# A change to a kernel

A Trainium2 kernel in raw Bass. Each change is traced through the code before it is run; then its result is given, and at the end why.

## The inputs

From the reference program:

~~~python
D_MODEL = 1024
BATCH = 1
SEQ = 256
DEPTH = 1
HEAD_DIM = 64
DSA_HEADS = 16
DSA_KV_DIM = 64
IDX_HEADS = 8
IDX_DIM = 32
DSA_TOPK = 256
NSA_HEADS = 16
NSA_KV_HEADS = 2
NSA_GROUP = NSA_HEADS // NSA_KV_HEADS
CMP_BLOCK = 32
CMP_STRIDE = 16
SEL_BLOCK = 64
SEL_TOPN = 4
WINDOW = 512
SSD_INNER = 2 * D_MODEL
SSD_HEAD_DIM = 64
SSD_HEADS = SSD_INNER // SSD_HEAD_DIM
SSD_GROUPS = 4
SSD_HPG = SSD_HEADS // SSD_GROUPS
SSD_STATE = 128
SSD_CONV_DIM = SSD_INNER + 2 * SSD_GROUPS * SSD_STATE
CONV_WIDTH = 4
SSD_CHUNK = 128
D_FF = 4 * D_MODEL
Q_BLOCK = 128
EPS = 1e-6
NEG = -1e30
IN_SPLITS = (DSA_HEADS * HEAD_DIM, DSA_KV_DIM, DSA_KV_DIM, IDX_HEADS * IDX_DIM, IDX_DIM, IDX_HEADS,
             NSA_HEADS * HEAD_DIM, 6 * NSA_KV_HEADS * HEAD_DIM, 3 * NSA_HEADS,
             SSD_INNER, SSD_CONV_DIM, SSD_HEADS, 3 * D_MODEL)
D_IN = sum(IN_SPLITS)
DEPTH_2 = 2
EPS_RMS = 1e-6
EPS_LN = 1e-5
W_CONV = D_MODEL
CONV_K = 31
W_POOL = D_MODEL
POOL_WINDOWS = (2, 4, 8, 16)
def setup_inputs(seed=0):
    out = dict(first_inputs(seed))
    for name, value in second_inputs(seed + 1).items():
        if name != "x":
            out[name + "_2"] = value
    return out
def setup_inputs(seed=0):
    import zlib
    import numpy as np
    out = dict(_drawn_inputs(seed))
    spreads = {}
    factors = {'dsa_q_norm': 8.0,
     'dsa_k_norm': 8.0,
     'nsa_q_norm': 8.0,
     'nsa_k_norm': 8.0,
     'nsa_cmp_pos': 8.0,
     'ssd_conv_b': 3.809,
     'ssd_d': 6.833,
     'ssd_norm_g': 5.202,
     'norm2_g': 3.207,
     'norm_even_2': 7.798,
     'conv_a_b_2': 61.642,
     'ln_a_g_2': 64.0,
     'ln_a_b_2': 64.0,
     'pool_b_2': 31.372,
     'pool_scale_2': 2.826,
     'norm_odd_2': 39.04,
     'conv_c_b_2': 36.08,
     'b_rg_2': 195.674,
     'b_ig_2': 64.0,
     'final_norm_2': 23.088}
    for name, (base, spread) in spreads.items():
        noise = np.random.default_rng([zlib.crc32(name.encode()), seed]).standard_normal(out[name].shape)
        drawn = base * np.exp(spread * noise) if base else spread * noise
        out[name] = jnp.asarray(drawn.astype(out[name].dtype))
    for name, factor in factors.items():
        out[name] = (out[name] * factor).astype(out[name].dtype)
    return out
~~~

## The kernel

This version passes the check below. Parts that the changes do not touch are left out, as marked.

~~~python
from contextlib import ExitStack
import concourse.bass as bass
from concourse import mybir
F32 = mybir.dt.float32
F32R = mybir.dt.float32r
ALU = mybir.AluOpType
ACT = mybir.ActivationFunctionType
AX = mybir.AxisListType
P = 128
S = 256
NT = S // P
D = 1024
KD = D // P
HD = 64
NEG = -1e30
MARK = -3e38
TOPK = 64
SCALE = HD ** -0.5
N_CMP = 15
SSD_H = 32
FFC = 4 * D // P
LRU_H = 12
CONV_K = 31
WINDOWS = (2, 4, 8, 16)
RING = 5
HIS = 3
AHEAD = 2
TOK = 408
TOK_IW, TOK_NG, TOK_DT, TOK_DV, TOK_VS, TOK_VW = 0, 8, 56, 88, 152, 280
COLUMNS = [("norm1", 8), ("dq_g", 1), ("dk_g", 1), ("nq_g", 1), ("nk_g", 3), ("cmp_pos", 64),
           ("ssd_cw", 96), ("ssd_cb", 24), ("ssd_d", 16), ("ssd_g", 16), ("norm2", 8),
           ("even_g", 8), ("even_cw", 248), ("even_cb", 8), ("ln_g", 8), ("ln_b", 8), ("pool_b", 8),
           ("pool_s", 8), ("odd_g", 8), ("odd_cw", 48), ("odd_cb", 12), ("b_rg", 12), ("b_ig", 12),
           ("lam", 12), ("final_g", 8)]
AT, _n = {}, 0
for _name, _w in COLUMNS:
    AT[_name] = _n
    _n += _w
NCOLS = _n
PHASES = [("iq", 2, 8), ("ik", 1, 8), ("dk", 1, 8), ("kc", 1, 8), ("vc", 1, 8), ("ks", 1, 8), ("kw", 1, 8),
          ("dq", 8, 8), ("nq", 8, 8), ("xbc", 24, 8), ("sz", 16, 8), ("mg", 24, 8),
          ("br_dsa", 8, 8), ("br_nsa", 8, 8), ("br_ssd", 8, 16), ("w_out", 8, 8),
          ("ff1", 32, 8), ("ff2", 8, 32), ("val_glu", 16, 8), ("b_val", 8, 8), ("b_gate", 8, 8),
          ("a_gate", 8, 8), ("pool", 8, 2), ("even_yb", 8, 8), ("even_ya", 8, 8), ("xr", 12, 8), ("gate", 12, 8),
          ("rg_ig", 24, 1), ("odd_out", 8, 12)]
ON_VECTOR = {"br_dsa", "br_nsa", "br_ssd", "w_out", "ff2", "even_yb", "even_ya", "odd_out"}
PLAIN = {"br_dsa", "br_nsa", "b_val", "pool", "rg_ig"}
XT, HH, HL, DQ, NQ, SZ, XB, MGA, MGB, XD = 0, 8, 16, 24, 32, 40, 56, 80, 88, 96
KCP, DK, KC, VC, KS, KW = 40, 44, 45, 46, 47, 48
WTOK, HF0 = 56, 69
WCMP = 80
RL, IDX = 96, 100
IQ, IKZ = 112, 114
XW, HST = 112, 116
HF = 116
FFH, FFL, FFR, FFS = 24, 56, 88, 92
UB, VA, TA, AC, GA, GB, BV, DP, YA, YB, YAL, YBL, SQ = 24, 33, 41, 49, 57, 65, 73, 82, 90, 98, 106, 33, 114
XC, U2, TI, GG, LA, R2, W1, LYH, LYL = 24, 36, 48, 60, 72, 84, 96, 36, 72
ARENA = 124
def schedule():
    out = []
    jobs = {name: [("job", name, i) for i in range(n)] for name, n, _ in PHASES}
    out += [("norm", 0)] + [("split", "h0", c) for c in range(8)] + [("tok", 0), ("tok", 1)]
    for name in ("iq", "ik", "dk", "kc", "vc", "ks", "kw"):
        out += jobs[name]
        if name == "ik":
            out.append(("softplus",))
    out += [("acum",), ("cmp_in",), ("cmp_mm",)]
    out += [("qsq", 0), ("qsq", 1), ("qap", 0), ("qsq", 2), ("qap", 1), ("qsq", 3), ("qap", 2), ("qap", 3)]
    for n, job in enumerate(jobs["dq"] + jobs["nq"]):
        out.append(job)
        if n >= 1:
            out.append(("qm", n - 1))
        if n % 2 == 1:
            out.append(("idx", n // 2))
        if n in (9, 15):
            out.append(("select", n // 15))
    out += [("qm", 15), ("qroot",), ("vcmp",)]
    soft = []
    for i in range(48 + 4):
        group = []
        for stage, lag in (("sA", 0), ("sE", 1), ("sR", 2), ("sB", 3), ("sC", 4)):
            if 0 <= i - lag < 48:
                group.append((stage, i - lag))
        group += {2: [("pA", 0)], 5: [("pB", 0)], 8: [("pA", 1)], 11: [("pB", 1)]}.get(i, [])
        soft.append(group)
    prep = [[("btr",)], [("xtr", 0)], [("xtr", 1)], [("st", 0)], [("xtr", 2)], [("st", 1)], [("xtr", 3)],
            [("st", 2)], [("xtr", 4)], [("st", 3)], [("xtr", 5)], [("xtr", 6)], [("xtr", 7)],
            [("cbt", 0)], [("cbt", 1)]]
    quads = []
    for i in range(16 + 3):
        group = []
        for stage, lag in (("uA", 0), ("uE", 1), ("uB", 3)):
            if 0 <= i - lag < 16:
                group.append((stage, i - lag))
        quads.append(group)
    filler = soft + prep + quads
    mg = jobs["mg"]
    wide = jobs["xbc"] + jobs["sz"] + mg[0:8] + jobs["br_dsa"] + mg[8:16] + jobs["br_nsa"] + mg[16:24]
    at = 0
    for n, job in enumerate(wide):
        if n == 24:
            out += [("xconv", 23), ("xsilu", 22), ("xsilu", 23)]
        out.append(job)
        want = (n + 1) * len(filler) // (len(wide) - 2)
        while at < min(want, len(filler)):
            out += filler[at]
            at += 1
        if job[1] == "xbc":
            if job[2] >= 1:
                out.append(("xconv", job[2] - 1))
            if job[2] >= 2:
                out.append(("xsilu", job[2] - 2))
    out += sum(filler[at:], [])
    out += [("ynorm",)] + [("split", "y", c) for c in range(16)]
    for c in range(8):
        out += [jobs["br_ssd"][c], ("split", "mix", c)]
    out += jobs["w_out"] + [("norm", 1)] + [("split", "h1", c) for c in range(8)]
    for j in range(34):
        if j < 32:
            out.append(jobs["ff1"][j])
        if 1 <= j < 33:
            out.append(("ffsq", j - 1))
        if j >= 2:
            out.append(("split", "ff", j - 2))
    out += jobs["ff2"]
    out += [("norm", 2)] + [("split", "h2", c) for c in range(8)] + [("pads",)]
    pool, a_gate, even_yb = jobs["pool"], jobs["a_gate"], jobs["even_yb"]
    val_glu, b_val = jobs["val_glu"], jobs["b_val"]
    first = val_glu[0:4]
    for i in range(8):
        first += [b_val[i]] + val_glu[4 + 12 * i // 8:4 + 12 * (i + 1) // 8]
    conv, columns = 0, 0
    for job in first + jobs["b_gate"] + pool[0:4] + a_gate[0:4] + pool[4:8] + a_gate[4:8]:
        out.append(job)
        columns += {"pool": 2, "b_val": 10}.get(job[1], 8)
        while conv < min(32, (columns - 24) // 10):
            out.append(("econv", conv))
            conv += 1
        if job[1] == "b_val":
            out.append(("winsum", job[2]))
        elif job[1] == "pool":
            out.append(("split", "yb", job[2]))
    out += [("econv", n) for n in range(conv, 32)]
    out += [("ln",)] + even_yb[0:3] + [("lnv",)] + even_yb[3:5]
    for c in range(8):
        out += ([even_yb[5 + c // 2]] if c in (0, 2, 4) else []) + [("lnout", c), ("split", "ya", c)]
    out += jobs["even_ya"]
    out += [("norm", 3)] + [("split", "h3", c) for c in range(8)]
    xr, rg_ig = jobs["xr"], jobs["rg_ig"]
    for j in range(12):
        out.append(xr[j])
        if j >= 1:
            out.append(("oconv", j - 1))
        if j in (6, 10):
            out += rg_ig[8 * (j // 4 - 1):8 * (j // 4)]
            out += [("lru", h) for h in range(j // 4 * 4 - 4, j // 4 * 4 - 2)]
        if j in (8,):
            out += [("lru", 2), ("lru", 3)]
    out += [("oconv", 11)] + rg_ig[16:24] + [("lru", h) for h in range(6, 12)]
    for j in range(12):
        out.append(jobs["gate"][j])
        if j == 3:
            out += [("uroot", h) for h in range(12)]
        if j >= 4:
            out.append(("scan", j - 4))
        if j >= 5:
            out.append(("scanout", j - 5))
    for h in range(8, 12):
        out += [("scan", h), ("scanout", h - 1)]
    out += [("scanout", 11)] + [("split", "ly", c) for c in range(12)]
    out += jobs["odd_out"] + [("norm", 4), ("store",)]
    at, splits = 0, {}
    order = [s for s in out if s[0] == "job"]
    starts = []
    for s in order:
        starts += [s] * {name: k for name, _, k in PHASES}[s[1]]
    units = len(starts) // 8
    for u in range(units):
        if starts[8 * u][1] not in PLAIN:
            splits.setdefault(("norm", 0) if u < AHEAD else starts[8 * (u - AHEAD)], []).append(("wsplit", u))
    final = []
    for s in out:
        final += splits.get(s, []) + [s]
    out = final
    assert len(set(out)) == len(out)
    return out
def psum_tenants(steps):
    turns = {"proj": [], "score": [], "turn": [], "pv": [], "mean": []}
    where = {}
    def add(group, key, readers):
        where[key] = (group, len(turns[group]))
        turns[group].append(readers)
    for s in steps:
        k = s[0]
        if k == "job":
            add("proj", s, "D" if s[1] in ON_VECTOR else "A")
        elif k in ("tok", "cmp_mm", "idx", "cbt", "st"):
            add("score", s, "A")
        elif k in ("sA", "pA"):
            add("score", s, "D")
        elif k == "qm":
            if s[1] == 0:
                add("mean", ("qroot",), "A")
        elif k == "uA":
            add("score", s, "AD" if s[1] >= 8 else "D")
        elif k in ("vcmp", "pB", "sB", "btr"):
            add("turn", s, "A")
        elif k == "xtr":
            add("turn", s, "D")
        elif k == "sC" and (s[1] < 16 or s[1] % 2 == 1):
            add("pv", s, "A")
        elif k == "uB":
            add("pv", s, "D")
        elif k in ("norm", "qsq", "acum", "ynorm"):
            add("mean", s, "A")
        elif k == "ln":
            add("mean", s, "A")
        elif k == "lnv":
            add("mean", s, "A")
    return where, turns
def program(nc, x_t, w_stream, w_tok, w_cmp, cols, rows, out):
    steps = schedule()
    where, turns = psum_tenants(steps)
    slots = {"proj": 3, "score": 2, "turn": 1, "pv": 1, "mean": 1}
    blocks, first = {}, {}
    at = 0
    order = [s for s in steps if s[0] == "job"]
    for s in order:
        n = next(k for name, _, k in PHASES if name == s[1])
        first[s], blocks[s] = at, n
        at += n
    n_units = at // 8
    assert at % 8 == 0 and w_stream.shape[0] == n_units
    milestone, used, filled_at = 0, {}, {}
    for s in order:
        for b in range(first[s], first[s] + blocks[s]):
            if b % 8 == 7 or b == first[s] + blocks[s] - 1:
                milestone += 1
            if b % 8 == 7:
                used[b // 8] = milestone
        filled_at[s] = milestone
    with ExitStack() as ctx:
        def sb(name, shape):
            return ctx.enter_context(nc.sbuf_tensor(name, shape, F32))
        def psum(name, shape):
            return ctx.enter_context(nc.psum_tensor(name, shape, F32))
        sems = {}
        def sem(name):
            if name not in sems:
                sems[name] = ctx.enter_context(nc.semaphore(name))
            return sems[name]
        def under(name, shape, back):
            return nc.alloc_sbuf_tensor_at(name, shape, F32R, offset=nc.sbuf_base - back)
        arena = sb("arena", [P, ARENA, S])
        arena_r = [under(f"arena_r{c}", [P, 4, S], (ARENA - c) * S * 4) for c in range(0, ARENA, 4)]
        ring = sb("ring", [P, RING, 8, P])
        ring_lo = under("ring_lo", [P, RING, 8, P], RING * 8 * P * 4)
        ring_hi = ctx.enter_context(nc.sbuf_tensor("ring_hi", [P, HIS, 8, P], F32R))
        par = sb("par", [P, NCOLS])
        row = sb("row", [P, 2 * SSD_H])
        tok = sb("tok", [P, NT, TOK])
        sbuf_s = sb("sbuf_s", [P, 4, 512])
        sbuf_t = sb("sbuf_t", [P, 2, 512])
        raw = sb("raw", [P, 3, 3 + S])
        th = sb("th", [P, 3, S])
        sqb = sb("sqb", [P, 2, S])
        root = sb("root", [P, 2, S])
        rinv = sb("rinv", [P, S])
        kk_d = sb("kk_d", [P, 2, S])
        kk_s = sb("kk_s", [P, 2, 2, S])
        kk_w = sb("kk_w", [P, 2, 2, S])
        kk_c = sb("kk_c", [P, 2, 2, 32])
        kcr = sb("kcr", [P, 2, 2, 32])
        vcl = sb("vcl", [P, 4, P])
        pc = arena[:, RL:RL + 2, :].rearrange("p c s -> p (c s)").rearrange("p (h n) -> p h n", n=32)
        ec = arena[:, RL + 2, :].rearrange("p (h n) -> p h n", n=16)
        rq = sb("rq", [P, 64])
        pct = arena[:, IQ:IQ + 4, :].rearrange("p (t c) s -> p t (c s)", t=NT)
        bmt = kk_d[:, :, :].rearrange("p a s -> p (a s)").rearrange("p (g n) -> p g n", g=4)
        cbt = kk_s[:, :, :, :].rearrange("p t a s -> p t (a s)")
        caus = sb("caus", [P, NT, S])
        jneg = sb("jneg", [P, P])
        dmask = arena[:, IDX + 2:IDX + 4, :]
        ident = sb("ident", [P, P])
        ones = sb("ones", [P, P])
# ... lines 287 to 313 left out
        def A(c, n=1):
            return arena[:, c, :] if n == 1 else arena[:, c:c + n, :]
        def R(c):
            return arena_r[c // 4][:, c % 4, :]
        def flat(c, n):
            return arena[:, c:c + n, :].rearrange("p c s -> p (c s)")
# ... lines 320 to 327 left out
        def col(name, i=0):
            return par[:, AT[name] + i:AT[name] + i + 1]
        def slot(key):
            g, n = where[key]
            return bank[g][n % slots[g]][:, 0:256 if g == "mean" else 512]
        def turn(key):
            return where[key][1]
        def readers_done(eng, key):
            g, n = where[key]
            prev = n - slots[g]
            if prev >= 0:
                for e in turns[g][prev]:
                    eng.wait_ge(read[g, e], sum(e in r for r in turns[g][:prev + 1]))
        def was_read(eng, key, reader="A"):
            g, n = where[key]
            eng.wait_ge(read[g, reader], sum(reader in r for r in turns[g][:n + 1]))
        parts = {"y": (lambda c: A(SZ + c), lambda c: R(XB + c), lambda c: R(XD + c), "yf_ready", "P"),
                 "mix": (lambda c: A(MGA + c), lambda c: R(HH + c), lambda c: R(HL + c), "mixf_ready", "P"),
                 "ff": (lambda c: A(FFS + c % 4), lambda c: R(FFH + c), lambda c: R(FFL + c), "ffs_ready", "D"),
                 "ya": (lambda c: A(SQ + c), lambda c: R(YA + c), lambda c: R(YAL + c), "yaf_ready", "P"),
                 "yb": (lambda c: A(GB + c), lambda c: R(YB + c), lambda c: R(YBL + c), "ybf_ready", "P"),
                 "ly": (lambda c: A(GG + c), lambda c: R(LYH + c), lambda c: R(LYL + c), "lyf_ready", "P")}
# ... lines 350 to 353 left out
        def source_count(tag, c):
            return c + 1 + (8 * int(tag[1]) if tag[0] == "h" else 0)
        split_units = [s[1] for s in steps if s[0] == "wsplit"]
        hi_slot = {u: n % HIS for n, u in enumerate(split_units)}
        hi_before = {u: split_units[n - HIS] if n >= HIS else None for n, u in enumerate(split_units)}
        hi_turn = {u: n + 1 for n, u in enumerate(split_units)}
        unit_of = {}
        for s in order:
            for b in range(first[s], first[s] + blocks[s]):
                unit_of.setdefault(b // 8, s[1])
        def on_gpsimd(u):
            if unit_of[u] in ("val_glu", "b_gate", "a_gate", "even_yb", "xr", "gate"):
                return True
            if unit_of[u] in ("xbc",):
                return hi_turn[u] % 3 > 0
            return hi_turn[u] % 2 == 0
# ... lines 370 to 373 left out
        def remainder(eng, u):
            eng.wait_ge(sem("w_hi_ready"), hi_turn[u])
            return eng.tensor_tensor(ring_lo[:, u % RING, :, :].rearrange("p k n -> p (k n)"),
                                     ring[:, u % RING, :, :].rearrange("p k n -> p (k n)"),
                                     ring_hi[:, hi_slot[u], :, :].rearrange("p k n -> p (k n)").bitcast(F32),
                                     ALU.subtract)
        def part_remainder(eng, tag, c):
            src, hi, lo, _, _ = parts[tag]
            eng.wait_ge(sem(f"hi_{tag}"), c + 1)
            return eng.tensor_tensor(lo(c), src(c), hi(c).bitcast(F32), ALU.subtract)
        qn = [(A(DK), S, 52), (A(KS), S, 54), (A(KW), S, 55),
              (kcr[:, 0, :, :].rearrange("p g n -> p (g n)"), 64, 53)]
        def soft(i):
            if i < 16:
                return i // 8, i % 8, kk_d[:, :, :], DQ, dmask, TOK_DV, None
            u, kind = (i - 16) // 2, (i - 16) % 2
            t, c = u // 8, u % 8
            g = c // 4
            kk = (kk_w if kind else kk_s)[:, g, :, :]
            return t, c, kk, NQ, caus, (TOK_VW if kind else TOK_VS) + 64 * g, kind + 1
        CONSTS, ZEROS = 6 + 4 * 16, 21
        SMALL_ZEROS = 13
        block = ctx.enter_context(nc.Block())
        @block.sync
        def _(sp_eng):
            sp_eng.dma_start(arena[:, XT:XT + 8, :], x_t).then_inc(sem("x_in"), 16)
            sp_eng.dma_start(par[:, :], cols).then_inc(sem("par_in"), 16)
            sp_eng.dma_start(wtok, w_tok).then_inc(sem("wtok_in"), 16)
            for u in range(n_units):
                if u >= RING:
                    sp_eng.wait_ge(filled["proj"], used[u - RING])
                sp_eng.dma_start(ring[:, u % RING, :, :].rearrange("p k n -> p (k n)"),
                                 w_stream[u]).then_inc(w_in[u % RING], 16)
            sp_eng.wait_ge(sem("hf_ready"), 40)
            sp_eng.dma_start(out, arena[:, HF:HF + 8, :]).then_inc(sem("stored"), 16)
            sp_eng.wait_ge(sem("stored"), 16)
        @block.gpsimd
        def _(pool):
            consts = sem("consts")
            counts, last = {}, []
            def note(semaphore):
                n = str(semaphore.name)
                counts[n] = counts.get(n, 0) + 1
                last[:] = [semaphore, counts[n]]
            def settle():
                if last:
                    pool.wait_ge(*last)
            def link(ins):
                ins.then_inc(sem("pool_chain"), 1)
                note(sem("pool_chain"))
                settle()
            n = [0]
            def const(ins):
                ins.then_inc(consts, 1)
                note(consts)
                n[0] += 1
# ... lines 430 to 447 left out
            for s in steps:
# ... lines 449 to 484 left out
                elif k == "job" and s[1] == "mg":
# ... lines 486 to 488 left out
                    pool.tensor_scalar(gate, gate, 0.5, 0.5, ALU.mult, ALU.add)\
                        .then_inc(sem("mg_ready"), 1); note(sem("mg_ready"))
                elif k == "wsplit" and on_gpsimd(s[1]):
                    remainder(pool, s[1]).then_inc(sem("w_lo_pool"), 1); note(sem("w_lo_pool"))
                elif k == "split" and parts[s[1]][4] == "P":
                    part_remainder(pool, s[1], s[2]).then_inc(sem(f"lo_{s[1]}"), 1)
                    note(sem(f"lo_{s[1]}"))
# ... lines 496 to 517 left out
        def _(act):
# ... lines 519 to 521 left out
            def note(semaphore):
                n = str(semaphore.name)
                counts[n] = counts.get(n, 0) + 1
                last[:] = [semaphore, counts[n]]
            def settle():
                if last:
                    act.wait_ge(*last)
            def link(ins):
                ins.then_inc(sem("act_chain"), 1)
                note(sem("act_chain"))
                settle()
            def take(key):
                act.wait_ge(filled[where[key][0]], turn(key) + 1)
                return slot(key)
            act.wait_ge(sem("zeros"), SMALL_ZEROS)
            ths = [0]
            for s in steps:
                k = s[0]
                if k == "norm":
                    ps = take(s)
                    act.activation(root[:, 0, :], ps, ACT.Sqrt, bias=small[:, 0:1]).then_inc(read["mean", "A"], 1); note(read["mean", "A"])
                elif k == "tok":
                    ps = take(s)
                    act.activation(tok[:, s[1], :], ps[:, 0:TOK], ACT.Copy).then_inc(read["score", "A"], 1); note(read["score", "A"])
                elif k == "softplus":
                    act.wait_ge(read["score", "A"], 2)
                    act.activation(gates[:, :, :], tok[:, :, TOK_NG:TOK_NG + 48], ACT.Tanh, scale=0.5)\
                        .then_inc(sem("gate_tanh"), 1); note(sem("gate_tanh"))
                    act.wait_ge(sem("row_in"), 16)
                    act.activation(ea[:, :], row[:, 32:64], ACT.Exp).then_inc(sem("ea_ready"), 1); note(sem("ea_ready"))
                    act.wait_ge(sem("abs_ready"), 1)
                    act.activation(sp[:, 1, :], sp[:, 1, :], ACT.Exp, scale=-1.0).then_inc(sem("expabs_ready"), 1); note(sem("expabs_ready"))
                elif k == "acum":
                    ps = take(s)
                    act.activation(ac[:, :], ps[:, 0:96], ACT.Copy).then_inc(read["mean", "A"], 1); note(read["mean", "A"])
                    act.wait_ge(sem("decarg_ready"), 1)
                    act.activation(dec[:, :], dec[:, :], ACT.Exp).then_inc(sem("dec_ready"), 1); note(sem("dec_ready"))
                elif k == "cmp_mm":
                    ps = take(s)
                    k_cmp, v_cmp = [ps[0:64, 256 * v:256 * v + 2 * N_CMP].rearrange("p (g n) -> p g n", g=2)
# ... lines 562 to 572 left out
                elif k == "idx":
# ... lines 574 to 578 left out
                    act.activation(arena[:, RL + 2 * (i % 2):RL + 2 * (i % 2) + 2, 0:kl], ps, ACT.Relu)\
                        .then_inc(read["score", "A"], 1); note(read["score", "A"])
                elif k == "vcmp":
                    ps = take(s)
                    for b in range(2):
# ... lines 584 to 588 left out
                    ins.then_inc(read["turn", "A"], 1); note(read["turn", "A"])
                elif k == "qroot":
                    ps = take(s)
                    act.activation(root[:, 0, 0:64], ps[:, 0:64], ACT.Sqrt, bias=small[:, 0:1])\
# ... lines 593 to 641 left out
                elif k == "uE":
# ... lines 643 to 655 left out
                    act.activation(l, l, ACT.Exp).then_inc(sem("l_ready"), 1); note(sem("l_ready"))
                elif k == "wsplit":
                    u = s[1]
                    act.wait_ge(w_in[u % RING], 16 * (u // RING + 1))
                    if hi_before[u] is not None:
                        act.wait_ge(filled["proj"], used[hi_before[u]])
                    act.activation(ring_hi[:, hi_slot[u], :, :].rearrange("p k n -> p (k n)"),
                                   ring[:, u % RING, :, :].rearrange("p k n -> p (k n)"), ACT.Copy)\
                        .then_inc(sem("w_hi_ready"), 1); note(sem("w_hi_ready"))
                elif k == "split":
                    _, tag, c = s
                    src, hi, lo, ready, _ = parts[tag]
# ... lines 668 to 676 left out
                elif k == "lnv":
                    ps = take(s)
                    act.activation(root[:, 0, :], ps, ACT.Sqrt, bias=small[:, 1:2]).then_inc(read["mean", "A"], 1); note(read["mean", "A"])
                elif k == "lnout":
                    c = s[1]
                    act.wait_ge(sem("ln_z"), c + 1)
# ... lines 683 to 689 left out
                elif k == "job" and s[1] not in ON_VECTOR:
# ... lines 691 to 697 left out
                    elif name == "iq":
                        act.activation(A(IQ + j), ps, ACT.Copy).then_inc(done, 1); note(done)
                    elif name == "ik":
                        act.wait_ge(sem("zeros"), ZEROS)
                        for a in range(4):
# ... lines 703 to 735 left out
                        act.activation(A(DP + j), ps, ACT.Copy)
                        act.activation(bv[:, j, 16:16 + S], ps, ACT.Copy, scale=1.0 / WINDOWS[j // 2]).then_inc(done, 1); note(done)
                    elif name in ("sz", "a_gate", "b_gate", "gate"):
                        to = {"sz": SZ, "a_gate": GA, "b_gate": GB, "gate": GG}[name]
                        if name == "sz" and j == 0:
                            act.wait_ge(sem("kk_ready"), 4)
                        act.activation(A(to + j), ps, ACT.Copy, scale=0.5)
                        b = ths[0]
                        ths[0] += 1
                        if b == 0:
                            act.wait_ge(sem("silu_done"), 24)
                        if b >= 3:
                            act.wait_ge(sem("gated"), b - 2)
                        act.activation(th[:, b % 3, :], ps, ACT.Tanh, scale=0.5).then_inc(done, 1); note(done)
                    elif name == "rg_ig":
                        h = j // 2
                        if j % 2 == 0:
                            link(act.activation(A(U2 + h), ps, ACT.Tanh, bias=half[:, 16 + h:17 + h], scale=0.5))
                            act.activation(A(U2 + h), A(U2 + h), ACT.Tanh, bias=half[:, 40 + h:41 + h],
                                           scale=half[:, 40 + h:41 + h]).then_inc(done, 1); note(done)
                        else:
                            act.activation(A(TI + h), ps, ACT.Tanh, bias=half[:, 28 + h:29 + h], scale=0.5)\
                                .then_inc(done, 1); note(done)
        @block.vector
        def _(dve):
            counts, last = {}, []
            def note(semaphore):
                n = str(semaphore.name)
                counts[n] = counts.get(n, 0) + 1
                last[:] = [semaphore, counts[n]]
            def settle():
                if last:
                    dve.wait_ge(*last)
            def link(ins):
                ins.then_inc(sem("dve_chain"), 1)
                note(sem("dve_chain"))
                settle()
            def pair(ins):
                ins.then_inc(sem("dve_chain"), 1)
                note(sem("dve_chain"))
                dve.wait_ge(sem("dve_chain"), counts[str(sem("dve_chain").name)] - 1)
            def take(key):
                dve.wait_ge(filled[where[key][0]], turn(key) + 1)
                return slot(key)
            zeros = [0]
            def fill(ap, value):
                dve.memset(ap, value).then_inc(sem("zeros"), 1)
                note(sem("zeros"))
                zeros[0] += 1
            fill(mean_d[:, :], 1.0 / D)
            fill(small[:, 0:1], 1e-6)
            fill(small[:, 1:2], 1e-5)
            fill(ones[:, :], 1.0)
            fill(ident[:, :], 0.0)
            fill(caus[:, :, :], 0.0)
            fill(jneg[:, :], 0.0)
            fill(cneg[:, :, :], 0.0)
            fill(cvis[:, :, :], 1.0)
            fill(mean_h[:, 0:64], 0.0)
            fill(mean_h[:, 64:128], 0.0)
            dve.wait_ge(sem("zeros"), zeros[0])
            fill(mean_h[0:64, 0:64], 1.0 / HD)
            fill(mean_h[64:128, 64:128], 1.0 / HD)
            assert zeros[0] == SMALL_ZEROS
            dve.wait_ge(sem("par_in"), 16)
            link(dve.tensor_scalar(half[:, 0:16], par[:, AT["ln_g"]:AT["ln_g"] + 16], 0.5, None, ALU.mult))
            link(dve.tensor_scalar(half[:, 16:40], par[:, AT["b_rg"]:AT["b_rg"] + 24], 0.5, None, ALU.mult))
            link(dve.tensor_scalar(half[:, 64:160], par[:, AT["ssd_cw"]:AT["ssd_cw"] + 96], 0.5, None, ALU.mult))
            link(dve.tensor_scalar(par[:, AT["ssd_cb"]:AT["ssd_cb"] + 24], par[:, AT["ssd_cb"]:AT["ssd_cb"] + 24],
                                   0.5, None, ALU.mult))
            link(dve.tensor_tensor(half[:, 56:64], par[:, AT["pool_b"]:AT["pool_b"] + 8],
                                   par[:, AT["pool_s"]:AT["pool_s"] + 8], ALU.mult))
            link(dve.tensor_tensor(half[:, 52:53], col("dk_g"), col("dq_g"), ALU.mult))
            link(dve.tensor_scalar(half[:, 53:56], par[:, AT["nk_g"]:AT["nk_g"] + 3], col("nq_g"), None, ALU.mult))
            sq = sem("sq_ready")
            ths = [0]
            for s in steps:
                k = s[0]
                settle()
                if k == "norm":
                    q = s[1]
                    h = HF0 if q == 0 else HF
                    if q == 0:
                        dve.wait_ge(sem("x_in"), 16)
                    for c in range(8):
                        dve.tensor_tensor(A(h + c), A(XT + c), A(XT + c), ALU.mult).then_inc(sq, 1); note(sq)
                    was_read(dve, s)
                    link(dve.reciprocal(rinv[:, :], root[:, 0, :]))
                    g = ("norm1", "norm2", "even_g", "odd_g", "final_g")[q]
                    for c in range(8):
                        dve.scalar_tensor_tensor(out=A(h + c), in0=A(XT + c), scalar=col(g, c), in1=rinv[:, :],
                                                 op0=ALU.mult, op1=ALU.mult).then_inc(sem("hf_ready"), 1)
                        note(sem("hf_ready"))
                elif k == "wsplit" and not on_gpsimd(s[1]):
                    remainder(dve, s[1]).then_inc(sem("w_lo_dve"), 1); note(sem("w_lo_dve"))
                elif k == "split" and parts[s[1]][4] == "D":
                    part_remainder(dve, s[1], s[2]).then_inc(sem(f"lo_{s[1]}"), 1)
                    note(sem(f"lo_{s[1]}"))
                elif k == "ffsq":
                    j = s[1]
                    was_read(dve, ("job", "ff1", j))
                    if j >= 4:
                        dve.wait_ge(sem("hi_ff"), j - 3)
                    dve.tensor_tensor(A(FFS + j % 4), A(FFR + j % 4), A(FFR + j % 4), ALU.mult)\
                        .then_inc(sem("ffs_ready"), 1); note(sem("ffs_ready"))
                elif k == "softplus":
                    for tile in (kcr, raw, kk_d, kk_s, kk_w, kk_c, vcl):
                        fill(tile[:], 0.0)
                    fill(ikz, 0.0)
                    assert zeros[0] == ZEROS
                    dve.wait_ge(sem("zeros"), ZEROS)
                    was_read(dve, ("tok", 1))
                    dve.wait_ge(sem("row_in"), 16)
                    for t in range(NT):
                        dve.tensor_tensor(sp[:, 0, 32 * t:32 * t + 32], tok[:, t, TOK_DT:TOK_DT + 32], row[:, 0:32],
                                          ALU.add)
                    link(dve.tensor_scalar(sp[:, 0, 64:76], par[:, AT["lam"]:AT["lam"] + 12], -1.0, None, ALU.mult))
                    dve.scalar_tensor_tensor(out=sp[:, 1, :], in0=sp[:, 0, :], scalar=-1.0, in1=sp[:, 0, :],
                                             op0=ALU.mult, op1=ALU.max)\
                        .then_inc(sem("abs_ready"), 1); note(sem("abs_ready"))
                    dve.wait_ge(sem("gate_tanh"), 1)
                    dve.tensor_scalar(gates[:, :, :], gates[:, :, :], 0.5, 0.5, ALU.mult, ALU.add)\
                        .then_inc(sem("gates_ready"), 1); note(sem("gates_ready"))
                    z, y, y2, acc = sp[:, 1, :], sp[:, 2, :], sp[:, 3, :], sp[:, 4, :]
                    dve.wait_ge(sem("expabs_ready"), 1)
                    link(dve.tensor_scalar(y2, z, 2.0, None, ALU.add))
                    link(dve.reciprocal(y, y2))
                    link(dve.tensor_tensor(y, y, z, ALU.mult))
                    link(dve.tensor_tensor(y2, y, y, ALU.mult))
                    link(dve.tensor_scalar(acc, y2, 1.0 / 17, None, ALU.mult))
                    for m in (15, 13, 11, 9, 7, 5, 3):
                        link(dve.scalar_tensor_tensor(out=acc, in0=acc, scalar=1.0 / m, in1=y2,
                                                      op0=ALU.add, op1=ALU.mult))
                    link(dve.scalar_tensor_tensor(out=acc, in0=acc, scalar=1.0, in1=y, op0=ALU.add, op1=ALU.mult))
                    link(dve.tensor_scalar(y, sp[:, 0, :], 0.0, None, ALU.max))
                    link(dve.scalar_tensor_tensor(out=sp[:, 5, :], in0=acc, scalar=2.0, in1=y,
                                                  op0=ALU.mult, op1=ALU.add))
                    link(dve.tensor_scalar(half[:, 40:52], sp[:, 5, 64:76], 2.0, None, ALU.mult))
                    dve.wait_ge(sem("ea_ready"), 1)
                    for t in range(NT):
                        dve.scalar_tensor_tensor(out=dta[:, 32 * t:32 * t + 32], in0=sp[:, 5, 32 * t:32 * t + 32],
                                                 scalar=-1.0, in1=ea[:, :], op0=ALU.mult, op1=ALU.mult)\
                            .then_inc(sem("dta_ready"), 1); note(sem("dta_ready"))
                elif k == "acum":
                    was_read(dve, s)
                    dve.tensor_tensor(dec[:, :], ac[:, 64:96], ac[:, 0:32], ALU.subtract)\
                        .then_inc(sem("decarg_ready"), 1); note(sem("decarg_ready"))
                elif k == "cmp_in":
                    for v, src in ((0, KC), (1, VC)):
                        was_read(dve, ("job", ("kc", "vc")[v], 0))
                        view = A(src).rearrange("p (m b) -> p b m", b=16)
                        for a in range(2):
                            at = AT["cmp_pos"] + 32 * v + 16 * a
                            for g in range(2):
                                r = slice(64 * g, 64 * g + 64)
                                for odd in range(2):
                                    pos = par[r, at + odd:at + 16:2].unsqueeze(2).to_broadcast([64, 8, N_CMP])
                                    ins = dve.tensor_tensor(kcp[64 * odd:64 * odd + 64, v, 8 * a:8 * a + 8, g, :],
                                                            view[r, odd::2, a:a + N_CMP], pos, ALU.add)
                    ins.then_inc(sem("kcp_ready"), 1)
                    note(sem("kcp_ready"))
                elif k == "qsq":
                    i = s[1]
                    src, w, _ = qn[i]
                    was_read(dve, ("cmp_mm",) if i == 3 else ("job", ("dk", "ks", "kw")[i], 0))
                    dve.tensor_tensor(sqb[:, i % 2, 0:w], src, src, ALU.mult).then_inc(sem("qsq_ready"), 1); note(sem("qsq_ready"))
                elif k == "qap":
                    i = s[1]
                    src, w, gain = qn[i]
                    was_read(dve, ("qsq", i))
                    link(dve.reciprocal(rinv[:, 0:w], root[:, i % 2, 0:w]))
                    kk = (kk_d, kk_s, kk_w, kk_c)[i]
                    for half_in in range(2):
                        a = 64 * half_in
                        for half_out in ((half_in,) if i == 0 else (0, 1)):
                            b = 64 * half_out
                            dst = kk[b:b + 64, half_out, :] if i == 0 else kk[b:b + 64, half_in, half_out, :]
                            rows_in, cut = slice(a, a + 64), slice(0, w)
                            if i == 3:
                                rows_in, cut = slice(b, b + 64), slice(32 * half_in, 32 * half_in + 32)
                            ins = dve.scalar_tensor_tensor(
                                out=dst, in0=src[rows_in, cut], scalar=half[rows_in, gain:gain + 1],
                                in1=rinv[rows_in, cut], op0=ALU.mult, op1=ALU.mult)
                    ins.then_inc(sem("kk_ready"), 1); note(sem("kk_ready"))
                elif k == "idx":
                    i = s[1]
                    t = i // 4
                    kl = P * (t + 1)
                    was_read(dve, s)
                    for h in range(2):
                        head = 2 * (i % 4) + h
                        rl = arena[:, RL + 2 * (i % 2) + h, 0:kl]
                        iw = tok[:, t, TOK_IW + head:TOK_IW + head + 1]
                        acc = A(IDX + t)[:, 0:kl]
                        if head == 0:
                            ins = dve.tensor_scalar(acc, rl, iw, None, ALU.mult)
                        else:
                            ins = dve.scalar_tensor_tensor(out=acc, in0=rl, scalar=iw, in1=acc,
                                                           op0=ALU.mult, op1=ALU.add)
                        if h == 0:
                            link(ins)
                    ins.then_inc(sem("rl_used"), 1); note(sem("rl_used"))
                    dve.wait_ge(sem("rl_used"), i + 1)
                elif k == "select":
                    t = s[1]
                    kl = P * (t + 1)
                    dve.wait_ge(sem("consts"), CONSTS)
                    acc = A(IDX + t)[:, 0:kl]
                    link(dve.tensor_tensor(acc, acc, caus[:, t, 0:kl], ALU.add))
                    for _ in range(TOPK // 8):
                        link(dve.max(m8[:, :], acc))
                        link(dve.match_replace(acc, m8[:, :], acc, MARK))
                    link(dve.tensor_scalar(acc, acc, MARK, 1.0, ALU.is_equal, ALU.subtract))
                    dve.scalar_tensor_tensor(out=dmask[:, t, 0:kl], in0=acc, scalar=-NEG, in1=caus[:, t, 0:kl],
                                             op0=ALU.mult, op1=ALU.add).then_inc(sem("select_done"), 1); note(sem("select_done"))
                    dve.wait_ge(sem("select_done"), t + 1)
                elif k == "qroot":
                    was_read(dve, ("qroot",))
                    link(dve.reciprocal(rq[:, :], root[:, 0, 0:64]))
                elif k == "pA":
# ... lines 956 to 1114 left out
                elif k == "lnv":
                    was_read(dve, s)
                    link(dve.reciprocal(rinv[:, :], root[:, 0, :]))
                    for c in range(8):
                        dve.tensor_tensor(A(AC + c), A(AC + c), rinv[:, :], ALU.mult).then_inc(sem("ln_z"), 1); note(sem("ln_z"))
                elif k == "lnout":
                    c = s[1]
                    dve.wait_ge(sem("ln_tanh"), c + 1)
# ... lines 1123 to 1180 left out
        def _(pe):
            pe.wait_ge(sem("zeros"), SMALL_ZEROS)
            for s in steps:
                k = s[0]
                if k == "norm":
                    q = s[1]
                    readers_done(pe, s)
# ... lines 1188 to 1191 left out
                    mm.then_inc(filled["mean"], 1)
                elif k == "tok":
                    t = s[1]
                    readers_done(pe, s)
# ... lines 1196 to 1201 left out
                    mm.then_inc(filled["score"], 1)
                elif k == "acum":
                    readers_done(pe, s)
                    pe.wait_ge(sem("consts"), CONSTS)
# ... lines 1206 to 1208 left out
                    pe.matmul(ps[:, 64:96], ones[:, :], dta[:, 0:32], start=True, stop=True)\
                        .then_inc(filled["mean"], 1)
                elif k == "cmp_mm":
                    readers_done(pe, s)
                    pe.wait_ge(sem("wcmp_in"), 16)
# ... lines 1214 to 1227 left out
                elif k == "idx":
# ... lines 1229 to 1231 left out
                    readers_done(pe, s)
                    was_read(pe, ("job", "ik", 0))
                    ps = slot(s).rearrange("p (h k) -> p h k", h=2)[:, :, 0:kl]
                    pe.matmul(ps, A(IQ + m)[:, P * t:P * t + P], ikz[:, 2 * pair:2 * pair + 2, 0:kl],
                              start=True, stop=True).then_inc(filled["score"], 1)
                elif k == "vcmp":
                    readers_done(pe, s)
                    was_read(pe, ("cmp_mm",))
                    pe.transpose(slot(s)[0:64, 0:64], kcr[0:64, 1, :, :].rearrange("p g n -> p (g n)"),
                                 ident[0:64, 0:64]).then_inc(filled["turn"], 1)
                elif k == "qm":
                    n = s[1]
                    key = ("qroot",)
                    if n == 0:
                        readers_done(pe, key)
# ... lines 1247 to 1290 left out
                elif k == "sC":
# ... lines 1292 to 1302 left out
                    for h in range(2):
                        for kt in range(t + 1):
                            n = 2 * kt + h
                            mm = pe.matmul(ps[64 * h:64 * h + 64, 0:P], tok[:, kt, v:v + 64],
                                           sbuf_t[:, i % 2, P * n:P * n + P], start=(gate is None and kt == 0),
                                           stop=(kt == t and gate in (None, 2)), skip_group_check=True)
# ... lines 1309 to 1380 left out
                elif k == "job":
# ... lines 1382 to 1384 left out
                    tag = {"br_ssd": "y", "w_out": "mix", "ff1": "h1", "ff2": "ff", "val_glu": "h2", "b_val": "h2",
                           "b_gate": "h2", "a_gate": "h2", "even_yb": "yb", "even_ya": "ya", "xr": "h3", "gate": "h3",
                           "odd_out": "ly"}.get(name, "h0")
                    if name == "br_dsa":
                        rhs = [A(DQ + c) for c in range(8)]
# ... lines 1390 to 1426 left out
def kernel(**inputs):
# ... lines 1428 to 1432 left out
    cuts = np.cumsum([0, 1024, 64, 64, 256, 32, 8, 1024, 768, 48, 2048, 3072, 32, 3072])
    (dq, dk, dv, iq, ik, iw, nq, nkv, ng, sz, xbc, dt, mg) = [w[:, cuts[i]:cuts[i + 1]] for i in range(13)]
    kc, vc, ks, vs, kw, vw = [nkv[:, 128 * i:128 * i + 128] for i in range(6)]
    def tiles(m):
        K, N = m.shape
        return m.reshape(K // 128, 128, N // 128, 128).transpose(2, 0, 1, 3)
# ... lines 1439 to 1441 left out
    weights = {
        "iq": tiles(iq), "ik": tiles(np.concatenate([ik] * 4, axis=1)), "dk": tiles(np.concatenate([dk, dk], axis=1)),
        "kc": tiles(kc), "vc": tiles(vc), "ks": tiles(ks), "kw": tiles(kw), "dq": tiles(dq), "nq": tiles(nq),
        "xbc": tiles(xbc), "sz": tiles(sz), "mg": tiles(mg),
# ... lines 1446 to 1449 left out
        "pool": a["pool_w_2"][0].reshape(4, 2, 128, 2, 128).transpose(0, 3, 1, 2, 4).reshape(8, 2, 128, 128),
        "even_ya": tiles(a["w_out_even_2"][0][:D]), "even_yb": tiles(a["w_out_even_2"][0][D:]), "xr": tiles(odd[:, :1536]), "gate": tiles(odd[:, 1536:]),
        "rg_ig": np.stack([a["w_rg_2"][0], a["w_ig_2"][0]], axis=1).reshape(24, 1, 128, 128),
        "odd_out": tiles(a["w_out_odd_2"][0]),
    }
    parts = []
    for s in schedule():
        if s[0] == "job":
            parts.append(weights[s[1]][s[2]])
    stream = np.concatenate(parts, axis=0)
    stream = np.ascontiguousarray(stream.reshape(-1, 8, 128, 128).transpose(0, 2, 1, 3)).reshape(-1, 128, 1024)
    w_tok = np.concatenate([iw, ng, dt, dv, vs, vw], axis=1).reshape(8, 128, TOK).transpose(1, 0, 2)
    w_cmp = a["nsa_cmp_w"][0].reshape(2, 16, 2, 64, 64).transpose(2, 3, 0, 1, 4).reshape(128, 2, 16, 64)
    def chunks(v):
        return v.reshape(-1, 128).T
    def twice(v):
        return np.concatenate([v, v]).reshape(128, 1)
# ... lines 1467 to 1488 left out
    aps = [nc.dram_tensor(k, v.shape, mybir.dt.from_np(v.dtype), kind="ExternalInput").ap() for k, v in arrays.items()]
    out = nc.dram_tensor("out_t", (128, 8, 256), F32, kind="ExternalOutput").ap()
# ... lines 1491 to 1495 left out
~~~

## The check

Each version is built for the chip and then run in the instruction-level simulator with its race detector on. The run must end, and the outputs must be finite and agree with the reference within bounds. A version can fail by a data race, a semaphore race, a deadlock, NaN or inf, wrong values, a read of memory that it has not written, or a refusal by the build. The simulator fills memory that was never written with NaN and refuses most reads of bytes that still belong to an earlier tile.

## Change 1, to the kernel above

~~~diff
--- before.py
+++ after.py
@@ -63,9 +63,7 @@
     out += [("norm", 0)] + [("split", "h0", c) for c in range(8)] + [("tok", 0), ("tok", 1)]
     for name in ("iq", "ik", "dk", "kc", "vc", "ks", "kw"):
         out += jobs[name]
-        if name == "ik":
-            out.append(("softplus",))
-    out += [("acum",), ("cmp_in",), ("cmp_mm",)]
+    out += [("cmp_in",), ("cmp_mm",)]
     out += [("qsq", 0), ("qsq", 1), ("qap", 0), ("qsq", 2), ("qap", 1), ("qsq", 3), ("qap", 2), ("qap", 3)]
     for n, job in enumerate(jobs["dq"] + jobs["nq"]):
         out.append(job)
@@ -73,9 +71,11 @@
             out.append(("qm", n - 1))
         if n % 2 == 1:
             out.append(("idx", n // 2))
+        if n == 1:
+            out.append(("softplus",))
         if n in (9, 15):
             out.append(("select", n // 15))
-    out += [("qm", 15), ("qroot",), ("vcmp",)]
+    out += [("qm", 15), ("qroot",), ("vcmp",), ("acum",)]
     soft = []
     for i in range(48 + 4):
         group = []
@@ -144,7 +144,10 @@
     out += [("econv", n) for n in range(conv, 32)]
     out += [("ln",)] + even_yb[0:3] + [("lnv",)] + even_yb[3:5]
     for c in range(8):
-        out += ([even_yb[5 + c // 2]] if c in (0, 2, 4) else []) + [("lnout", c), ("split", "ya", c)]
+        out += ([even_yb[5 + c // 2]] if c in (0, 2, 4) else []) + [("lnout", c)]
+        if c >= 3:
+            out.append(("split", "ya", c - 3))
+    out += [("split", "ya", c) for c in range(5, 8)]
     out += jobs["even_ya"]
     out += [("norm", 3)] + [("split", "h3", c) for c in range(8)]
     xr, rg_ig = jobs["xr"], jobs["rg_ig"]
@@ -178,7 +181,7 @@
     units = len(starts) // 8
     for u in range(units):
         if starts[8 * u][1] not in PLAIN:
-            splits.setdefault(("norm", 0) if u < AHEAD else starts[8 * (u - AHEAD)], []).append(("wsplit", u))
+            splits.setdefault(("tok", 0) if u < AHEAD else starts[8 * (u - AHEAD)], []).append(("wsplit", u))
     final = []
     for s in out:
         final += splits.get(s, []) + [s]
~~~

### Trace

1. The hunks in order.
 - Hunk 1: `softplus` no longer follows `ik`, and `acum` leaves its place before `cmp_in`. This touches, among others, semaphores `zeros`, `abs_ready`, `gate_tanh`, `expabs_ready` and `dta_ready`; buffers `kcr`, `raw`, `kk_d`, `kk_s`, `kk_w`, `kk_c`, `vcl`, `ikz`, `sp`, `gates`, `dta`; and the `mean` PSUM slot.
 - Hunk 2: `softplus` goes after job n = 1 of dq, following `("idx", 0)`. `acum` goes after `vcmp`.
 - Hunk 3: each `("split", "ya", c)` lags `lnout` by three, with 5 to 7 at the end (SQ, YA, YAL).
 - Hunk 4: the first two `wsplit` steps are put before `("tok", 0)` instead of before `("norm", 0)` (`ring`, `ring_hi`, `ring_lo`, `w_hi_ready`).

2. What `softplus` carries on the vector queue. Its branch opens with
 `for tile in (kcr, raw, kk_d, kk_s, kk_w, kk_c, vcl): fill(tile[:], 0.0)` and `fill(ikz, 0.0)`, then `assert zeros[0] == ZEROS`.
 The preamble makes 11 fills, then 2 more for `mean_h`, so 13, matching `SMALL_ZEROS = 13`. The softplus branch adds 7 + 1 = 8, giving 21 = `ZEROS`. The assert still holds, since it counts in emission order. So the `zeros` increments 14 to 21 are all inside the moved step. The move therefore carries more than the softplus arithmetic.

3. Who waits for those increments? On the activation queue, the `ik` job has `elif name == "ik": act.wait_ge(sem("zeros"), ZEROS)`, a wait for 21. The `ik` job itself has not moved: it is still the third proj tenant, after iq 0 and iq 1. Question: can the vector queue reach its eight fills without anything that the activation queue does after this wait?

4. Before the change: the vector order was norm 0, the h0 splits' part if any, wsplits, then `softplus`. Its fills come first in the branch, before `was_read(dve, ("tok", 1))`. The waits in front of it concern norm and weight or activation splits that precede `ik` on the activation queue. So 21 was reached and `ik` went on.

5. After the change, the schedule reads: iq 0, iq 1, ik, dk, kc, vc, ks, kw, `cmp_in`, `cmp_mm`, qsq/qap, dq 0, dq 1, `qm 0`, `idx 0`, `softplus`. On the vector queue, `cmp_in` comes before `softplus`. It begins with `was_read(dve, ("job", ("kc", "vc")[v], 0))`.
 With v = 0 this is job kc. Proj turns: iq 0 is 0, iq 1 is 1, ik is 2, dk is 3, kc is 4. None of these names is in `ON_VECTOR`, so each has reader "A", and `was_read` waits for `read["proj", "A"]` of at least 5.

6. Where does that value come from? Activation jobs issue in queue order: iq 0 and iq 1 take the count to 2 (the assignment of `done` itself is in left-out lines, but `was_read` on these turns counts exactly one A increment per job). Next is ik, stuck at `zeros` >= 21. dk and kc stand behind it on the same queue, and a wait holds what follows it in the program. So the count stays at 2 and never reaches 5.

7. Could another instruction raise `zeros`? The only printed increment is `fill`, whose `zeros[0]` count must equal 21 by the assert at the vector queue's own softplus step. Before that step it stands at 13. Parts of the other engines' programs are left out, but the vector queue itself waits `zeros` >= 21 right after its 21st fill as proof of its own fills, which fits a single producer. On the printed lines no increment lies between 13 and the moved fills.
 So: activation holds at 13 of 21; vector holds at 2 of 5; the fills lie behind the vector's wait. This is a closed cycle, with no dependence on timing.

8. Could the run fail before it gets there, through the hunk 4 move? The first two wsplits now sit after norm 0 and the h0 splits. The activation copy waits `w_in[u % RING] >= 16 * (u // RING + 1)`, so 16, from sync's load of units 0 and 1, which needs no `filled`, as u < RING. `hi_before` is None for turns 0 and 1. The remainder waits `w_hi_ready` at 1 and 2, raised in the same schedule order. The first reader of unit 0 is job iq 0, after both tok steps. No cycle there. The proj waits in PE on the low part are in left-out lines; their semaphores keep the same counts, since the order of wsplits is unchanged.

9. Does `acum` matter before the hang? It now follows `vcmp`, and `mean` has one slot. `psum_tenants` recomputes turns from the new list: norm 0, four qsq, qroot, then acum. The waits follow those turns, so the slot bookkeeping adjusts. It is never reached.

10. If the cycle were absent, would the moved fills still be safe? The qap steps write `kk_d` through `kk_c`, earlier in the list than the fills, which would zero them afterwards. That would give wrong keys. It is a second fault, but lies behind the first.

11. Hunk 3: split c waits on `yaf_ready`, produced by `lnout` for the same c; the lag puts the consumer later than its producer. SQ is 114 to 121, YA 90 to 97, YAL 106 to 113: disjoint, one slot per c, so a lag of three overwrites nothing within these. Order c = 0 to 7 is kept, so the `hi_ya` and `lo_ya` counts hold. The bodies are partly left out, and nothing printed points to a fault.

12. Would the race detector speak first? Up to the stall the instructions are those of the passing order: norm, splits, tok, iq. `ikz` is not written, as ik stops at its wait, and PE's `idx 0` waits on ik's read, so no unwritten bytes are read. Nothing in the build asserts fails: every step is still unique in the list.

13. Weighing: the certain failure is the cycle of activation's `zeros` wait in ik against vector's wait for kc in `cmp_in`, with the fills behind it on every schedule. The zeroing of finished keys ranks second and is never reached. The forecast is a hang early in the run.

Verdict before the run: it deadlocks (chance of passing: 2 in 100).

### Result

The version deadlocked.

~~~text
DeadlockException: Deadlock detected!
simulate(): machine quiescent with 22 timeline(s) still parked — deadlock:
  core 0 I-103: parked on SemWait { wait: SyncWait { sync_type: semaphore, id: 100, ant_name: Some("proj_filled"), wait_mode: sem_ge_imm, wait_value: Some(6), wait_reg: None }, receive_overhead_ns: 0 }
  core 0 I-1580: parked on SemWait { wait: SyncWait { sync_type: semaphore, id: 126, ant_name: Some("zeros"), wait_mode: sem_ge_imm, wait_value: Some(21), wait_reg: None }, receive_overhead_ns: 8 }
  core 0 I-3920: parked on SemWait { wait: SyncWait { sync_type: semaphore, id: 129, ant_name: Some("w_hi_ready"), wait_mode: sem_ge_imm, wait_value: Some(7), wait_reg: None }, receive_overhead_ns: 7 }
  core 0 I-765: parked on SemWait { wait: SyncWait { sync_type: semaphore, id: 129, ant_name: Some("w_hi_ready"), wait_mode: sem_ge_imm, wait_value: Some(6), wait_reg: None }, receive_overhead_ns: 35 }
[cut]
~~~

## Trying a fix

Steps 3 to 7 found this fault. I-1580, parked on `zeros` >= 21, is the `ik` wait of step 3; the rest of the message is cut. The repair must raise the eight fills before `cmp_in`, while the softplus arithmetic stays late, so here they get their own step after `ik`.

~~~diff
--- before.py
+++ after.py
@@ -64,4 +64,6 @@
     for name in ("iq", "ik", "dk", "kc", "vc", "ks", "kw"):
         out += jobs[name]
+        if name == "ik":
+            out.append(("clear",))
     out += [("cmp_in",), ("cmp_mm",)]
     out += [("qsq", 0), ("qsq", 1), ("qap", 0), ("qsq", 2), ("qap", 1), ("qsq", 3), ("qap", 2), ("qap", 3)]
@@ -842,5 +844,5 @@
                     dve.tensor_tensor(A(FFS + j % 4), A(FFR + j % 4), A(FFR + j % 4), ALU.mult)\
                         .then_inc(sem("ffs_ready"), 1); note(sem("ffs_ready"))
-                elif k == "softplus":
+                elif k == "clear":
                     for tile in (kcr, raw, kk_d, kk_s, kk_w, kk_c, vcl):
                         fill(tile[:], 0.0)
@@ -848,4 +850,5 @@
                     assert zeros[0] == ZEROS
                     dve.wait_ge(sem("zeros"), ZEROS)
+                elif k == "softplus":
                     was_read(dve, ("tok", 1))
                     dve.wait_ge(sem("row_in"), 16)
~~~

The fills return to their passing place, before the vector waits for `kc`, so `ik` can proceed and step 10's zeroing of finished keys goes too. The count stays 21, and the new step has no PSUM tenant. The late `softplus` and `acum` keep one order on all printed engines. The remaining risk is a left-out alias of `sp`, `dta`, `ac` or `dec`, or a left-out wait tied to their old place; a pass is more likely. Chance of passing: 82 in 100.

The patched version passed the check.

The run confirms the cure, though not on a chip: the fills precede every vector wait on activation work behind `ik`. The softplus arithmetic and `acum` stay late; only the fills keep their old place. "The repair must raise the eight fills before `cmp_in`" is too weak: they must precede the vector `remainder` of turn 7, before kc. The try also says of I-1580 that "the rest of the message is cut", but three more parked lines are printed, and the waits on `w_hi_ready` among them point to this earlier stall. So steps 3 to 7 found only the activation side of the fault and the place of the fills. No run tested a hunk alone, so none is separately proven.

## Why change 1 failed

The cycle closes before `cmp_in`. Each job here is one unit, and `wsplit` u precedes job u - 2. Turn 5 (unit 4) stands before `ik`, turn 6 (unit 5) before dk and turn 7 (unit 6) before kc. Activation stops in `ik`, so `w_hi_ready` stays at 5. Odd turns go to vector and even ones to gpsimd: I-3920 is likely vector at turn 7, in front of the fills, and I-765 likely gpsimd at turn 6. I-103 fits sync at u = 10, since `used[5]` is 6; it is a victim.

In the passing kernel `softplus` followed `ik` directly, before wsplit 5.

The rule comes from the code's queue order and the Trainium skill on PSUM: ScalarE and VectorE queues are strict FIFO. A chip would hang too (not run): the Trainium skill on hangs names unsatisfiable semaphore waits as a cause.

The trace in hindsight. The trace's forecast of a deadlock was right. Steps 2 and 3 decided it.

Step 7, resting on steps 5 and 6, names the wrong wait for vector, and step 13 repeats it: both leave out the wsplits between the jobs. Step 7 says "vector holds at 2 of 5", but vector parks earlier, at the turn 7 `remainder`. The kc wait would also be unsatisfiable, but is not reached. The try took its bound of `cmp_in` from this reading; its patch puts the fills early enough all the same.

Two smaller slips concern order. Step 4 puts norm 0 in front of the wsplits, but before the change wsplit 0, which goes to vector, came before norm 0. Step 12 calls the instructions up to the stall those of the passing order, but hunk 4 had moved wsplits 0 and 1 behind norm 0. Neither slip touches the verdict.

The result settles the doubt in step 7: no hidden increment lifted `zeros` to 21. Steps 6, 7, 8 and 11 leaned partly on left-out lines and said so.

Step 10's second fault, fills zeroing finished keys, was not run. The patched version lacks it: the fills precede the qap and `cmp_mm` writes on the list, and the `ik` job waits for all 21 before it goes on.

To carry over. When a schedule step moves later, list every semaphore increment and buffer fill inside its branch, and check each unmoved waiter on another queue against the waits that now precede the moved step on its own queue.
